# A change to a kernel

A Trainium2 kernel in raw Bass. Each change is traced through the code before it is run; then its result is given, and at the end why.

## The inputs

From the reference program:

~~~python
D_MODEL = 1024
BATCH = 1
SEQ = 2048
DEPTH = 1
DEC_BATCH = 8
DEC_SEQ = 8
PAST_LEN = 8192
PAGE_SIZE = 128
PLE_DIM = 256
NORM_EPS = 1e-6
GLA_HEADS = 4
GLA_DK = D_MODEL // 2 // GLA_HEADS
GLA_DV = D_MODEL // GLA_HEADS
GLA_KEY = GLA_HEADS * GLA_DK
GLA_VAL = GLA_HEADS * GLA_DV
GLA_LOWRANK = 16
GLA_TAU = 16.0
GLA_CHUNK = 64
DIL_GROUPS = ((128, 1), (512, 4), (2048, 16))
DIL_HEADS = 4
DIL_HD = 128
DIL_WIDTH = DIL_HEADS * DIL_HD
DIL_QKV = len(DIL_GROUPS) * DIL_WIDTH
IN_SPLITS = (GLA_KEY, GLA_KEY, GLA_VAL, GLA_VAL, GLA_LOWRANK,
             DIL_QKV, DIL_QKV, DIL_QKV, DIL_WIDTH, D_MODEL, D_MODEL)
IN_WIDTH = sum(IN_SPLITS)
kernel_name = "gla_dilated_window_gated_hybrid_step"
_drawn_inputs = setup_inputs
def setup_inputs(seed: int = 0) -> dict:
    key = jax.random.key(seed)
    ks = jax.random.split(key, 24)
    f32 = jnp.float32
    nrm = lambda k, shape, sc: jax.random.normal(k, shape, f32) * sc
    buf_len = [min(w, PAST_LEN) for (w, _) in DIL_GROUPS]
    return {
        "x_prompt": nrm(ks[0], (BATCH, SEQ, D_MODEL), 1.0),
        "x_sample": nrm(ks[1], (DEC_BATCH, DEC_SEQ, D_MODEL), 1.0),
        "state_gla": nrm(ks[2], (DEPTH, DEC_BATCH, GLA_HEADS, GLA_DK, GLA_DV), 1.0),
        "cache_kv_w128": nrm(ks[3], (DEPTH, DEC_BATCH, buf_len[0], 2, DIL_HEADS, DIL_HD), 1.0),
        "cache_kv_w512": nrm(ks[4], (DEPTH, DEC_BATCH, buf_len[1], 2, DIL_HEADS, DIL_HD), 1.0),
        "cache_kv_w2048": nrm(ks[5], (DEPTH, DEC_BATCH, buf_len[2], 2, DIL_HEADS, DIL_HD), 1.0),
        "p_prompt": nrm(ks[6], (DEPTH, BATCH, SEQ, PLE_DIM), 1.0),
        "p_sample": nrm(ks[7], (DEPTH, DEC_BATCH, DEC_SEQ, PLE_DIM), 1.0),
        "g_pre": 1.0 + nrm(ks[8], (DEPTH, D_MODEL), 0.02),
        "g_post": 1.0 + nrm(ks[9], (DEPTH, D_MODEL), 0.02),
        "w_in": nrm(ks[10], (DEPTH, D_MODEL, IN_WIDTH), D_MODEL ** -0.5),
        "w_gla_lr": nrm(ks[11], (DEPTH, GLA_LOWRANK, GLA_KEY), GLA_LOWRANK ** -0.5),
        "b_gla_lr": nrm(ks[12], (DEPTH, GLA_KEY), 0.02),
        "g_gla_norm": 1.0 + nrm(ks[13], (DEPTH, GLA_VAL), 0.02),
        "w_gla_branch": nrm(ks[14], (DEPTH, GLA_VAL, D_MODEL), GLA_VAL ** -0.5),
        "w_dil_branch": nrm(ks[15], (DEPTH, DIL_WIDTH, D_MODEL), DIL_WIDTH ** -0.5),
        "w_out": nrm(ks[16], (DEPTH, D_MODEL, D_MODEL), D_MODEL ** -0.5),
        "w_ple_proj": nrm(ks[17], (DEPTH, PLE_DIM, D_MODEL), PLE_DIM ** -0.5),
        "w_ple_gate": nrm(ks[18], (DEPTH, D_MODEL, D_MODEL), D_MODEL ** -0.5),
    }
def setup_inputs(seed=0):
    import zlib
    import numpy as np
    out = dict(_drawn_inputs(seed))
    spreads = {}
    factors = {'g_post': 4.255, 'b_gla_lr': 6.569, 'g_gla_norm': 4.157}
    for name, (base, spread) in spreads.items():
        noise = np.random.default_rng([zlib.crc32(name.encode()), seed]).standard_normal(out[name].shape)
        drawn = base * np.exp(spread * noise) if base else spread * noise
        out[name] = __import__('jax').numpy.asarray(drawn.astype(out[name].dtype))
    for name, factor in factors.items():
        out[name] = (out[name] * factor).astype(out[name].dtype)
    return out
~~~

## The kernel

This version passes the check below. Parts that the changes do not touch are left out, as marked.

~~~python
from contextlib import ExitStack
import numpy as np
import concourse.bass as bass
from concourse import mybir
F32 = mybir.dt.float32
F16 = mybir.dt.float16
ALU = mybir.AluOpType
ACT = mybir.ActivationFunctionType
AX_X = mybir.AxisListType.X
P = 128
BANK = 512
D_MODEL = 1024
SEQ = 2048
DEC_BATCH = 8
DEC_SEQ = 8
SAMPLES = DEC_BATCH * DEC_SEQ
TOKENS = SEQ + SAMPLES
# ... lines 18 to 20 left out
HEADS = 4
GLA_DK = 128
GLA_DV = 256
GLA_KEY = HEADS * GLA_DK
GLA_VAL = HEADS * GLA_DV
LOWRANK = 16
GLA_TAU = 16.0
GLA_CHUNK = 64
HD = 128
# ... lines 30 to 38 left out
U_GQ = 0
U_GK = GLA_KEY
U_GV = 2 * GLA_KEY
# ... lines 42 to 48 left out
U_WIDTH = U_GB + D_MODEL
COLUMN_TILES = U_WIDTH // BANK
PIECE = 2
PIECES = K_TILES // PIECE
W_SCALE = 64.0
START = 1
def apart(eng):
    eng.nop(nofuse=True)
class Core:
    def __init__(self, nc):
        self.nc = nc
# ... lines 60 to 63 left out
    def bind(self, ctx, prefix=""):
        nc = self.nc
        sems = []
        ctx.callback(self.clear, sems)
        def sb(name, shape, dt=F32):
            return ctx.enter_context(nc.sbuf_tensor(prefix + name, shape, dt))
        def sem(name, start=START):
            sems.append(nc.alloc_semaphore(name=prefix + name))
            if start:
                nc.gpsimd.sem_inc(sems[-1], start)
            return sems[-1]
        def banks(name):
            return [ctx.enter_context(nc.psum_tensor(f"{prefix}{name}{b}", [P, BANK], F32)) for b in range(8)]
        return sb, sem, banks
def normalize_inputs(core, x_prompt, x_sample, g_pre, w_view, raw, raw_loaded, identity, xn_hi, xn_lo):
    nc = core.nc
    with ExitStack() as ctx:
        sb, sem, banks = core.bind(ctx)
# ... lines 82 to 96 left out
        scaled = sem("scaled")
# ... lines 98 to 105 left out
        def wait(eng, sem, n):
            if n > 0:
                eng.wait_ge(sem, START + n)
# ... lines 109 to 138 left out
        def _(act):
# ... lines 140 to 149 left out
            for i, (tiles, rows) in enumerate(GROUPS_X):
# ... lines 151 to 153 left out
                for k in range(K_TILES):
                    act.wait_ge(turned_ready, START + i * K_TILES + k + 1)
                    act.activation(xn_hi[:, k, i * BANK:i * BANK + n], turned[k][:, :n], ACT.Copy,
                                   scale=g[:, k:k + 1]).then_inc(hi_ready, 1)
        @block.vector
        def _(dve):
            def scale(i):
                tiles, rows = GROUPS_X[i]
                dve.wait_ge(rstd_ready, START + i + 1)
                for t in range(tiles):
                    dve.tensor_scalar(x[i % 2][:rows, t, :], x[i % 2][:rows, t, :], rstd[i % 2][:rows, t:t + 1], None,
                                      ALU.mult).then_inc(scaled, 1)
            scale(0)
            dve.wait_ge(g_loaded, START + 16)
            for i, (tiles, rows) in enumerate(GROUPS_X):
# ... lines 169 to 171 left out
                for k in range(K_TILES):
                    dve.wait_ge(hi_ready, START + i * K_TILES + k + 1)
                    dve.scalar_tensor_tensor(out=xn_lo[:, k, i * BANK:i * BANK + n], in0=turned[k][:, :n],
                                             scalar=g[:, k:k + 1], in1=xn_hi[:, k, i * BANK:i * BANK + n],
                                             op0=ALU.mult, op1=ALU.subtract).then_inc(lo_ready, 1)
        @block.tensor
        def _(pe):
            pe.wait_ge(ident_ready, START + 1)
            for i, (tiles, rows) in enumerate(GROUPS_X):
                pe.wait_ge(scaled, START + i * TILES + tiles)
                for k in range(K_TILES):
                    wait(pe, lo_ready, (i - 1) * K_TILES + k + 1)
                    for t in range(tiles):
                        last = pe.transpose(turned[k][:, t * P:t * P + rows], x[i % 2][:rows, t, k * P:(k + 1) * P],
                                            identity[:rows, :rows])
                    last.then_inc(turned_ready, 1)
def window_mask():
    i, j = np.arange(SPAN)[:, None], np.arange(SPAN)[None, :]
    before = np.where(j >= i, 0.0, MASKED)
    own = np.where(j <= i, 0.0, MASKED)
    return np.concatenate([before, own], axis=1).astype(np.float32)
# ... lines 193 to 198 stand in the diff
    return np.broadcast_to(row.reshape(1, -1), (P, HEADS * halves * C)).copy()
CACHE_BLOCKS = [(g, r) for g, (_, dil) in enumerate(WINDOWS) for r in range(min(dil, DEC_SEQ))]
N_CACHE = len(CACHE_BLOCKS)
N_BLOCKS = N_CACHE + 1
NEW_KEYS = GROUPS * DEC_SEQ
KEYS = N_CACHE * P + NEW_KEYS
QUAD = 32
PER_BANK = BANK // P
SCORE_BANKS = -(-N_BLOCKS // PER_BANK)
def sample_mask():
    mask = np.full((P, KEYS), MASKED, np.float32)
    for t in range(DEC_SEQ):
        one = np.full(KEYS, MASKED, np.float32)
# ... lines 212 to 215 left out
        for g, (window, dil) in enumerate(WINDOWS):
            back = t - np.arange(DEC_SEQ)
            one[N_CACHE * P + g * DEC_SEQ:][:DEC_SEQ][(back >= 0) & (back % dil == 0)] = 0.0
        mask[t::QUAD] = one
    return mask
SLOTS = 2
TILE_SLOTS = TOKEN_TILES * SLOTS
ORDER = ([U_GQ, U_GK, U_GV, U_GV + BANK]
         + [column + g * WIDTH for g in range(GROUPS) for column in (U_DQ, U_DK, U_DV)]
# ... lines 225 to 233 stand in the diff
CUT_SLOT, CUT_PERIOD = 170, 10
def wait(eng, sem, n):
    if n > 0:
        eng.wait_ge(sem, n)
class Stores:
    def __init__(self, sem):
        self.stored = [[sem(f"stored{e}{s}", start=0) for s in range(2)] for e in range(2)]
    def wait_tiles(self, eng, tiles):
        for e in range(2):
            for s in range(2):
                n = sum(1 for m in range(tiles * TOKEN_TILES) if m % 2 == e and m // 2 % 2 == s)
                wait(eng, self.stored[e][s], n * 16)
class Gla:
    def __init__(self, core, bind, bank, U, row0, C, halves, steps, period, state_in, state_out, L, w_lr, b_lr, causal, starts,
                 identity, OA, name):
        sb, sem = bind
        self.U, self.row0, self.C, self.halves, self.steps, self.period = U, row0, C, halves, steps, period
        self.state_in, self.state_out, self.L, self.w_lr, self.b_lr = state_in, state_out, L, w_lr, b_lr
        self.causal, self.starts, self.identity, self.OA = causal, starts, identity, OA
# ... lines 253 to 255 left out
        self.qk = [sb(f"qk{s}", [T, 2 * GLA_KEY]) for s in range(2)]
        self.v = [sb(f"v{s}", [T, GLA_VAL]) for s in range(2)]
        self.z = sb("z", wide)
        self.log_a = sb("log_a", wide)
        self.decay = sb("decay", wide)
        self.grow = sb("grow", wide)
        self.to_end = sb("to_end", wide)
        self.shrink, self.end_decay = self.decay, self.to_end
        self.q_in = [sb(f"q_in{s}", wide) for s in range(2)]
        self.k_inv = sb("k_inv", wide)
        self.k_end = sb("k_end", wide)
        self.q_late = sb("q_late", [P, HEADS, C])
        self.k_early = sb("k_early", [P, HEADS, C])
        self.carry = [sb(f"carry{s}", [P, HEADS]) for s in range(2)]
        self.att = [sb(f"att{s}", [T, HEADS, T]) for s in range(2)]
        self.k_endT = [sb(f"k_endT{s}", [T, HEADS, P]) for s in range(2)]
        self.o = [sb(f"o{s}", [T, GLA_VAL]) for s in range(2)]
        self.state = [sb(f"state{s}", [P, HEADS, GLA_DV]) for s in range(2)]
        self.new_state = [self.state[1], self.state[0]] if self.carried else [sb(f"new_state{s}", [P, HEADS, GLA_DV]) for s in range(2)]
        self.lowrank = sb("lowrank", [LOWRANK + 1, steps * T])
        self.decay_w = sb("decay_w", [LOWRANK + 1, GLA_KEY])
        self.causal_sb = sb("causal_sb", [T, HEADS, T])
        self.starts_sb = sb("starts_sb", [P, HEADS * T])
        self.Z = self.KE = bank[0]
        self.Q = self.ATT = bank[1]
        self.K = bank[2]
        self.S = [bank[2], bank[1]]
        self.O = [bank[3], bank[4]]
        def one(x):
            return sem(f"{name}_{x}", start=0)
        def two(x):
            return [one(f"{x}{s}") for s in range(2)]
        self.const_loaded = one("const_loaded")
        self.decay_loaded = one("decay_loaded")
        self.zeroed = one("zeroed")
        self.qk_loaded, self.v_loaded, self.state_loaded = two("qk_loaded"), two("v_loaded"), two("state_loaded")
        self.o_stored, self.state_stored = two("o_stored"), two("state_stored")
        self.z_made = one("z_made")
        self.qk_turned = one("qk_turned")
        self.z_abs_ready = one("z_abs_ready")
        self.z_exp_ready = one("z_exp_ready")
        self.z_log_ready = one("z_log_ready")
        self.log_a_ready = one("log_a_ready")
        self.decay_ready = one("decay_ready")
        self.to_end_ready = one("to_end_ready")
        self.grow_ready = one("grow_ready")
        self.end_ready = one("end_ready")
        self.shrink_ready = one("shrink_ready")
        self.crossing_ready = one("crossing_ready")
        self.scaled = one("scaled")
        self.att_made = one("att_made")
        self.k_end_turned = one("k_end_turned")
        self.att_kept = one("att_kept")
        self.k_end_kept = one("k_end_kept")
        self.products = one("products")
        self.state_ready = one("state_ready")
        self.o_made = one("o_made")
        self.o_kept = one("o_kept")
    def parts(self, r):
        p = self.period
        def step(offset):
            c, at = divmod(r - offset, p)
            return c if at == 0 and 0 <= c < self.steps else None
        return step(0), step(1), step(p - 1), step(p)
    def rows(self, c):
        return slice(self.row0 + c * self.T, self.row0 + (c + 1) * self.T)
    def flat(self, tile):
        return tile[:, :, :, :].rearrange("p h b c -> p (h b c)") if len(tile.shape) == 4 else tile[:, :, :].rearrange("p h c -> p (h c)")
    def part(self, bank, half):
        return bank[:, :HEADS * self.T].rearrange("p (h b c) -> p h b c", h=HEADS, b=self.halves)[:, :, half, :]
    def done(self, eng):
        n = self.steps
        wait(eng, self.state_ready, n)
        for s in range(2):
            wait(eng, self.o_stored[s], n // 2 * 16)
        if self.carried:
            wait(eng, self.state_stored[0], 16)
        else:
            for s in range(2):
                wait(eng, self.state_stored[s], n // 2 * 16)
    def load(self, q, c):
        s = c % 2
        wait(q, self.qk_turned, c - 1)
        q.dma_start(self.qk[s][:, :], self.U[self.rows(c), U_GQ:U_GQ + 2 * GLA_KEY]).then_inc(self.qk_loaded[s], 16)
        wait(q, self.o_made, c - 1)
        q.dma_start(self.v[s][:, :], self.U[self.rows(c), U_GV:U_GV + GLA_VAL]).then_inc(self.v_loaded[s], 16)
        if not self.carried:
            wait(q, self.state_ready, c - 1)
            q.dma_start(self.state[s][:, :, :], self.state_in[c].rearrange("h d e -> d h e")).then_inc(self.state_loaded[s], 16)
# ... lines 345 to 351 left out
    def queue(self, q, r):
# ... lines 353 to 357 left out
        c, at = divmod(r - 2 + p, p)
        if at == 0 and 1 <= c < self.steps:
            self.load(q, c)
        c, at = divmod(r - p - 1, p)
# ... lines 362 to 427 left out
    def scalar(self, act, r):
        decays, prepare, attend, finish = self.parts(r)
        T, flat = self.T, self.flat
# ... lines 431 to 459 left out
    def start(self, dve):
        for s in range(2):
            dve.memset(self.att[s][:, :, :], 0.0).then_inc(self.zeroed, 1)
        if self.carried:
            dve.memset(self.state[0][:, :, :], 0.0).then_inc(self.zeroed, 1)
        dve.wait_ge(self.zeroed, 3 if self.carried else 2)
        dve.wait_ge(self.const_loaded, 32)
    def vector(self, dve, r):
        decays, prepare, attend, finish = self.parts(r)
        T, C, halves, flat, part, wide = self.T, self.C, self.halves, self.flat, self.part, self.wide
# ... lines 470 to 478 left out
        if finish is not None:
            c, s = finish, finish % 2
            dve.wait_ge(self.products, c + 1)
            if self.carried:
                wait(dve, self.o_made, c)
            else:
                dve.wait_ge(self.state_loaded[s], 16 * (c // 2) + 16)
                wait(dve, self.state_stored[s], 16 * (c // 2))
# ... lines 487 to 491 left out
            last.then_inc(self.state_ready, 1)
        if decays is not None:
            c = decays
            dve.wait_ge(self.z_log_ready, c + 1)
            dve.scalar_tensor_tensor(out=flat(self.log_a), in0=self.Z[:, :HEADS * T], scalar=0.0, in1=flat(self.z),
                                     op0=ALU.min, op1=ALU.subtract).then_inc(self.log_a_ready, 1)
        if prepare is not None:
            c, s = prepare, prepare % 2
            grow, end_decay, decay, to_end = self.grow, self.end_decay, self.decay, self.to_end
            dve.wait_ge(self.log_a_ready, c + 1)
            dve.tensor_tensor_scan(flat(decay), self.starts_sb[:, :], flat(self.log_a), 0.0,
                                   ALU.mult, ALU.add).then_inc(self.decay_ready, 1)
            dve.wait_ge(self.decay_ready, c + 1)
            dve.tensor_tensor(to_end[:, :, :, :], decay[:, :, :, C - 1:C].to_broadcast(wide), decay[:, :, :, :],
                              ALU.subtract).then_inc(self.to_end_ready, 1)
            dve.wait_ge(self.qk_turned, c + 1)
            dve.wait_ge(self.grow_ready, c + 1)
            wait(dve, self.o_made, c - 1)
            wait(dve, self.att_made, c)
            wait(dve, self.k_end_turned, c)
            scale = GLA_DK ** -0.5
            if halves == 2:
                dve.scalar_tensor_tensor(out=self.q_late[:, :, :], in0=part(self.Q, 1), scalar=scale, in1=grow[:, :, 1, :],
                                         op0=ALU.mult, op1=ALU.mult).then_inc(self.crossing_ready, 1)
            dve.scalar_tensor_tensor(out=self.q_in[s][:, :, 0, :], in0=part(self.Q, 0), scalar=scale, in1=grow[:, :, 0, :],
                                     op0=ALU.mult, op1=ALU.mult)
            dve.wait_ge(self.end_ready, c + 1)
            dve.tensor_tensor(self.k_end[:, :, halves - 1, :], part(self.K, halves - 1), end_decay[:, :, halves - 1, :], ALU.mult)
            ends = [grow[:, :, b, C - 1:C] for b in range(halves)]
            if halves == 2:
                dve.tensor_tensor(self.k_early[:, :, :], part(self.K, 0), end_decay[:, :, 0, :], ALU.mult).then_inc(self.crossing_ready, 1)
                dve.wait_ge(self.crossing_ready, c * 2 + 2)
                dve.tensor_tensor(self.q_in[s][:, :, 1, :], self.q_late[:, :, :], ends[0].to_broadcast([P, HEADS, C]), ALU.mult)
                dve.tensor_tensor(self.k_end[:, :, 0, :], self.k_early[:, :, :], ends[1].to_broadcast([P, HEADS, C]), ALU.mult)
                dve.tensor_tensor(self.carry[s][:, :].unsqueeze(2), ends[0], ends[1], ALU.mult)
            else:
# ... lines 528 to 533 stand in the diff
        sb, sem = bind
        self.U, self.mask_in, self.identity, self.OG = U, mask_in, identity, OG
        self.q = [sb(f"q{s}", [P, BLOCKS, HD]) for s in range(2)]
        self.k = [sb(f"k{s}", [P, BLOCKS, HD]) for s in range(2)]
        self.v = [sb(f"v{s}", [P, BLOCKS, HD]) for s in range(2)]
        self.qT = [sb(f"qT{s}", [P, P]) for s in range(2)]
        self.kT = sb("kT", [P, BLOCKS, P])
# ... lines 541 to 547 left out
        def one(x):
            return sem(f"win_{x}", start=0)
        self.mask_loaded = one("mask_loaded")
        self.qk_loaded = [one(f"qk_loaded{s}") for s in range(2)]
        self.v_loaded = [one(f"v_loaded{s}") for s in range(2)]
# ... lines 553 to 577 left out
    def load(self, q, g, h):
        s, n = h % 2, g * HEADS + h
        wait(q, self.turned, (n - 1) * BLOCKS)
        for tile, column in ((self.q, U_DQ), (self.k, U_DK)):
            at = column + g * WIDTH + h * HD
            for src, dst in self.pieces(self.U[0:SEQ, at:at + HD], tile[s][:, :, :], g):
                q.dma_start(dst, src).then_inc(self.qk_loaded[s], 16)
# ... lines 585 to 587 left out
        at = U_DV + g * WIDTH + h * HD
        for src, dst in self.pieces(self.U[0:SEQ, at:at + HD], self.v[s][:, :, :], g):
            q.dma_start(dst, src).then_inc(self.v_loaded[s], 16)
    def queue(self, q, g, r):
# ... lines 592 to 596 left out
        h, at = divmod(r - 6 + BLOCKS, BLOCKS)
# ... lines 598 to 600 left out
        h, at = divmod(r - 5 - BLOCKS, BLOCKS)
# ... lines 602 to 607 left out
    def done(self, eng):
        wait(eng, self.summed, GROUPS * self.STEPS)
        for h in range(HEADS - 2, HEADS):
            wait(eng, self.stored[h % 2], self.moved(GROUPS - 1, h, 1))
# ... lines 612 to 647 left out
    def scalar(self, act, g, r):
        if 0 <= r < self.STEPS:
            n, h, b, _, dil = self.at(g, r)
            act.wait_ge(self.turned, n + 1)
            wait(act, self.scored, n - 1)
            act.activation(self.qT[n % 2][:, :], self.TURN[:, 0:P], ACT.Copy)
            act.activation(self.kT[:, b, :], self.TURN[:, P:2 * P], ACT.Copy).then_inc(self.turned_kept, 1)
        if 2 <= r < self.STEPS + 2:
            n, h, b, a, _ = self.at(g, r - 2)
            act.wait_ge(self.top_ready, n + 1)
            wait(act, self.prob_turned, n - 1)
            result = self.result[h % 2]
            act.activation(self.prob[n % 2][:, a:, :], self.score[n % 2][:, a:, :], ACT.Exp, scale=SCALE,
                           bias=result[:, b, HD:HD + 1], accum_out=result[:, b, HD + 1:HD + 2]).then_inc(self.weighed, 1)
# ... lines 662 to 686 left out
class Samples:
    K_PIECES = [(0, 0, 1), (1, 0, 4), (2, 0, 4), (2, 4, 8)]
    def __init__(self, bind, bank, U, caches, mask_in, identity, OG):
        sb, sem = bind
        self.U, self.caches, self.mask_in, self.identity, self.OG = U, caches, mask_in, identity, OG
# ... lines 692 to 707 left out
        def one(x):
            return sem(f"sw_{x}", start=0)
        self.mask_loaded = one("mask_loaded")
        self.zeroed = one("zeroed")
        self.q_loaded = one("q_loaded")
        self.k_loaded = [one(f"k_loaded{p}") for p in range(len(self.K_PIECES) + 1)]
        self.v_loaded = one("v_loaded")
# ... lines 715 to 726 left out
        self.o_kept = one("o_kept")
        self.o_stored = [one(f"o_stored{s}") for s in range(2)]
# ... lines 729 to 744 left out
        rows = slice(SEQ + c * DEC_SEQ, SEQ + (c + 1) * DEC_SEQ)
        q.dma_start(self.q[:, :], self.U[rows, U_DQ:U_DQ + GROUPS * WIDTH]).then_inc(self.q_loaded, 16)
    def load_new(self, q, c, tile, column, sem):
        rows = slice(SEQ + c * DEC_SEQ, SEQ + (c + 1) * DEC_SEQ)
# ... lines 749 to 764 left out
    def queue(self, q, r):
        last = len(self.K_PIECES)
# ... lines 767 to 787 left out
    def done(self, eng):
        for s in range(2):
            wait(eng, self.o_stored[s], DEC_BATCH // 2 * HEADS * 16)
# ... lines 791 to 854 left out
    def scalar(self, act, r):
        c, u = divmod(r, SAMPLE_PERIOD)
        if not 0 <= c < DEC_BATCH:
            return
        for n in self.turned(u):
            act.wait_ge(self.k_turned, c * N_BLOCKS + n + 1)
            wait(act, self.block_scored, c * N_BLOCKS + n - 1)
            keys = P if n < N_CACHE else NEW_KEYS
            act.activation(self.kT[n % 2][:, :, :keys], self.KT[n % 2][:, :].rearrange("p (h k) -> p h k", h=HEADS)[:, :, :keys],
                           ACT.Copy).then_inc(self.k_kept, 1)
        if u == 8:
            act.wait_ge(self.top_ready, c + 1)
            result = self.result[c % 2]
            act.activation(self.prob[:, :], self.prob[:, :], ACT.Exp, scale=SCALE, bias=result[:, HD:HD + 1],
                           accum_out=result[:, HD + 1:HD + 2]).then_inc(self.weighed, 1)
    def start(self, dve):
        dve.memset(self.qT[:, :, :], 0.0).then_inc(self.zeroed, 1)
        dve.wait_ge(self.zeroed, 1)
        dve.wait_ge(self.mask_loaded, 16)
# ... lines 874 to 909 left out
class Cutter:
    def __init__(self, bind, weights, g_gla, cut_hi, cut_lo):
        sb, sem = bind
# ... lines 913 to 918 left out
        def one(x):
            return sem(f"cut_{x}", start=0)
# ... lines 921 to 932 left out
    def queue(self, sp, r):
        i = self.at(r + 5)
        if i is not None:
            wait(sp, self.lo_cut, i)
            _, view, k = self.slices[i]
            sp.dma_start(self.raw[:, :], view[:, k, :]).then_inc(self.loaded, 16)
        i = self.at(r - 1)
        if i is not None:
            sp.wait_ge(self.lo_cut, i + 1)
            sp.dma_start(self.cut_hi[:, i, :], self.hi[:, :]).then_inc(self.stored, 16)
            sp.dma_start(self.cut_lo[:, i, :], self.lo[:, :]).then_inc(self.stored, 16)
    def done(self, eng):
        wait(eng, self.stored, 32 * len(self.slices))
    def scalar(self, act, r):
        i = self.at(r)
        if i is not None:
            if i == 0:
                act.wait_ge(self.gains_ready, 1)
            act.wait_ge(self.loaded, 16 * (i + 1))
            wait(act, self.stored, 32 * i)
            act.activation(self.hi[:, :], self.raw[:, :], ACT.Copy, scale=self.gain(i)).then_inc(self.hi_cut, 1)
    def vector(self, dve, r):
        i = self.at(r)
        if i is not None:
            dve.wait_ge(self.hi_cut, i + 1)
            dve.scalar_tensor_tensor(out=self.lo[:, :], in0=self.raw[:, :], scalar=self.gain(i), in1=self.hi[:, :],
                                     op0=ALU.mult, op1=ALU.subtract).then_inc(self.lo_cut, 1)
    def start(self, pool):
        with pool.bass.allow_non_contiguous_dma(reason="gains, once"):
            pool.dma_start(self.gains[:, :], self.g_gla[0].rearrange("(k p) -> p k", p=P)).then_inc(self.gains_loaded, 16)
        pool.wait_ge(self.gains_loaded, 16)
        pool.tensor_scalar(self.gains[:, :], self.gains[:, :], W_SCALE, None, ALU.mult).then_inc(self.gains_ready, 1)
def project_and_attend(core, a, w_view, raw, raw_loaded, xn_hi, xn_lo, U, L, OG, OA, cut_hi, cut_lo, weights, identity, outs):
    nc = core.nc
    state_prompt, state_sample = outs[2:4]
    kv_prompt, kv_sample = outs[4:7], outs[7:10]
    caches = [a["cache_kv_w128"], a["cache_kv_w512"], a["cache_kv_w2048"]]
    with ExitStack() as ctx:
        sb, sem, banks = core.bind(ctx)
# ... lines 972 to 974 left out
        bank = banks("out")
        out, side = bank[0:3], bank[3:8]
        with ExitStack() as region:
            samples = Samples((core.bind(region)[0], sem), side, U, caches, a["sample_mask"], identity, OG)
        with ExitStack() as region:
            cutter = Cutter((core.bind(region)[0], sem), weights, a["g_gla_norm"], cut_hi, cut_lo)
            with ExitStack() as part:
                early = core.bind(part)[0]
                glr = early("glr", [P, K_TILES, LOWRANK])
                glr_hi = early("glr_hi", [P, K_TILES, LOWRANK], F16)
                glr_lo = early("glr_lo", [P, K_TILES, LOWRANK], F16)
                lowrank = early("lowrank", [LOWRANK + 1, TOKENS])
                empty = early("empty", [SAMPLES, (GROUPS - 1) * HEADS, HD + 2])
            with ExitStack() as part:
# ... lines 989 to 997 stand in the diff
        stored = stores.stored
        glr_loaded = sem("glr_loaded", start=0)
        lowrank_stored = sem("lowrank_stored", start=0)
        ones_ready = sem("ones_ready", start=0)
        empty_ready = sem("empty_ready", start=0)
        empty_stored = sem("empty_stored", start=0)
# ... lines 1004 to 1072 left out
        def _(pool):
# ... lines 1074 to 1091 left out
            for q in range(ALL_SLOTS):
# ... lines 1093 to 1098 left out
                done = (n - 1 - GLA_TILES) // 3
# ... lines 1100 to 1113 left out
        def cut_lo_piece(dve, i):
            n, p = divmod(i, PIECES)
            part = slice(p * PIECE, (p + 1) * PIECE)
# ... lines 1117 to 1147 left out
        def _(dve):
            dve.wait_ge(glr_loaded, 16)
            dve.wait_ge(glr_cut, 1)
            dve.scalar_tensor_tensor(out=glr_lo[:, :, :], in0=glr[:, :, :], scalar=W_SCALE, in1=glr_hi[:, :, :],
                                     op0=ALU.mult, op1=ALU.subtract).then_inc(glr_cut, 1)
# ... lines 1153 to 1155 left out
            for c in range(LOWRANK_CHUNKS):
                n = min(BANK, TOKENS - c * BANK)
                dve.wait_ge(glr_made, c + 1)
                dve.tensor_scalar(lowrank[0:LOWRANK, c * BANK:c * BANK + n], bank[c][0:LOWRANK, :n], 1.0 / W_SCALE, None,
                                  ALU.mult).then_inc(glr_kept, 1)
            for q in range(ALL_SLOTS):
                m, half = divmod(q, SLOTS)
                n, t = divmod(m, TOKEN_TILES)
                if n < COLUMN_TILES:
# ... lines 1165 to 1167 left out
                    if half == 1 and m % 2 == 1:
                        move_out(dve, m, lambda o, x: dve.tensor_scalar(o, x, 1.0 / W_SCALE, None, ALU.mult))
                cutter.vector(dve, q - CUT_SLOT)
                if q == GLA_SLOT - 1:
                    dve.wait_ge(lowrank_stored, 16)
                    dve.wait_ge(empty_stored, 16)
                    prompt_gla.start(dve)
# ... lines 1175 to 1183 stand in the diff
                    samples.start(dve)
                samples.vector(dve, q - SAMPLE_SLOT)
        @block.tensor
        def _(pe):
            pe.wait_ge(glr_cut, 2)
            for c in range(LOWRANK_CHUNKS):
                n = min(BANK, TOKENS - c * BANK)
# ... lines 1191 to 1217 left out
def mix_outputs(core, U, OG, OA, x_prompt, x_sample, p_prompt, p_sample, cut_hi, cut_lo, first, slices, g_post, identity, y_prompt, y_sample):
    nc = core.nc
    with ExitStack() as ctx:
        sb, sem, banks = core.bind(ctx, "mix_")
# ... lines 1222 to 1247 left out
        bank = banks("mix")
# ... lines 1249 to 1305 left out
        def _(sp):
# ... lines 1307 to 1321 left out
            def step(j, slots, early_rows, late_rows):
                for s in slots:
                    if s in early_rows:
                        sp.wait_ge(turned, START + chunk(j, "z", s, Z_CHUNKS - 1) + 1)
                        early(j + 2, s, early_rows[s])
                    sp.wait_ge(y_ready[s], START + j + 1)
                    if isinstance(j, int) and j == PAIRS:
                        sp.dma_start(y_sample.rearrange("b t d -> (b t) d"), x[s][:SAMPLES, :]).then_inc(y_stored[s], 16)
                    else:
                        sp.dma_start(y_prompt[0, tile_rows(2 * j + s), :], x[s][:, :]).then_inc(y_stored[s], 16)
                    if s in late_rows:
                        sp.wait_ge(y_stored[s], START + (j + 1) * 16)
                        late(j + 1, s, late_rows[s])
# ... lines 1335 to 1349 left out
        def _(pool):
# ... lines 1351 to 1362 left out
            def step(j, slots, rows, next_slots, next_rows):
                def link(instruction, s, step):
                    instruction.then_inc(m_step[s], 1)
                    pool.wait_ge(m_step[s], START + j * 3 + step)
                for s in next_slots:
                    norm_a(j + 1, s, next_rows)
                for s in slots:
                    pool.wait_ge(mean_m_ready[s], START + (j + 1) * 2)
                    link(pool.tensor_tensor(mean_m[s][:rows, 0:1], mean_m[s][:rows, 0:1], mean_m[s][:rows, 1:2], ALU.add), s, 1)
                    apart(pool)
                    link(pool.tensor_scalar(mean_m[s][:rows, 0:1], mean_m[s][:rows, 0:1], NORM_EPS, None, ALU.add), s, 2)
                    pool.wait_ge(h_ready[s], START + j)
                    link(pool.tensor_tensor(rstd_m[s][:rows, :], mean_m[s][:rows, 0:1], power[:rows, 0:1], ALU.pow), s, 3)
                    apart(pool)
                    pool.tensor_scalar(rstd_m[s][:rows, :], rstd_m[s][:rows, :], 1.0 / W_SCALE, None, ALU.mult).then_inc(rstd_m_ready[s], 1)
            iterations(pool, before, step)
        @block.scalar
        def _(act):
            for name in first:
                part = slice(first[name], first[name] + slices[name])
# ... lines 1383 to 1411 left out
            def step(j, slots, rows, next_slots, next_rows):
# ... lines 1413 to 1429 left out
                def gate(s):
                    act.wait_ge(gate_made[s], START + j + 1)
                    act.wait_ge(h_ready[s], START + j + 1)
                    for n in range(2):
                        act.activation(gb[s][:rows, n * BANK:(n + 1) * BANK], GATE[s][n][:rows, :], ACT.Sigmoid,
                                       scale=1.0 / W_SCALE).then_inc(gate_ready[s], 1)
# ... lines 1436 to 1455 left out
        def _(dve):
# ... lines 1457 to 1464 left out
            def prepare(q, s, rows):
                done = [0]
# ... lines 1467 to 1486 left out
                flat = share[s][:rows, :, :].rearrange("p g h -> p (g h)")
# ... lines 1488 to 1509 left out
            def step(j, slots, rows, next_slots, next_rows):
                def merge(s):
                    dve.wait_ge(y_made[s], START + j + 1)
                    dve.wait_ge(gates_ready[s], START + (j + 1) * 2)
                    for n in range(2):
                        part = slice(n * BANK, (n + 1) * BANK)
# ... lines 1516 to 1525 left out
                def add_out(s):
                    dve.wait_ge(rstd_m_ready[s], START + j + 1)
                    for n in range(2):
                        part = slice(n * BANK, (n + 1) * BANK)
# ... lines 1530 to 1534 left out
                def add_ple(s):
                    dve.wait_ge(proj_made[s], START + j + 1)
                    dve.wait_ge(gate_ready[s], START + (j + 1) * 2)
                    for n in range(2):
                        part = slice(n * BANK, (n + 1) * BANK)
# ... lines 1540 to 1568 left out
        def _(pe):
            def turn(j, stage, s, n, blocks, rows):
# ... lines 1571 to 1599 left out
            def step(j, slots, rows, next_slots, next_rows):
# ... lines 1601 to 1648 left out
def build(nc, a, outs):
# ... lines 1650 to 1654 left out
    U = nc.dram_tensor("U", (TOKENS, U_WIDTH), F32).ap()
    OG = nc.dram_tensor("OG", (TOKENS, GROUPS, HEADS * (HD + 2)), F32).ap()
    OA = nc.dram_tensor("OA", (TOKENS, GLA_VAL), F32).ap()
    L = nc.dram_tensor("L", (LOWRANK + 1, TOKENS), F32).ap()
    cut_hi = nc.dram_tensor("CUT_HI", (P, sum(slices.values()), D_MODEL), F16).ap()
    cut_lo = nc.dram_tensor("CUT_LO", (P, sum(slices.values()), D_MODEL), F16).ap()
    core = Core(nc)
    with ExitStack() as whole:
        sb, _, _ = core.bind(whole)
        identity = sb("identity", [P, P])
        with ExitStack() as until_projected:
            sb, sem, _ = core.bind(until_projected)
            xn_hi = sb("xn_hi", [P, K_TILES, TOKENS], F16)
            xn_lo = sb("xn_lo", [P, K_TILES, TOKENS], F16)
            raw = [sb(f"raw{s}", [P, PIECE, BANK]) for s in range(2)]
            raw_loaded = [sem(f"raw_loaded{s}", start=0) for s in range(2)]
            w_view = a["w_in"][0].rearrange("(k p) n -> p k n", p=P)
            normalize_inputs(core, a["x_prompt"], a["x_sample"], a["g_pre"], w_view, raw, raw_loaded, identity, xn_hi, xn_lo)
            project_and_attend(core, a, w_view, raw, raw_loaded, xn_hi, xn_lo, U, L, OG, OA, cut_hi, cut_lo, weights, identity, outs)
        mix_outputs(core, U, OG, OA, a["x_prompt"], a["x_sample"], a["p_prompt"], a["p_sample"], cut_hi, cut_lo, first, slices,
# ... lines 1675 to 1682 stand in the diff
_OUTS = [(1, SEQ, D_MODEL), (DEC_BATCH, DEC_SEQ, D_MODEL), (1, 1, HEADS, GLA_DK, GLA_DV),
         (1, DEC_BATCH, HEADS, GLA_DK, GLA_DV)] \
    + [(1, 1, w, 2, HEADS, HD) for w, _ in WINDOWS] + [(1, DEC_BATCH, w, 2, HEADS, HD) for w, _ in WINDOWS]
def kernel(**inputs):
    import concourse.bacc as _bacc
    from concourse.bass_utils import run_bass_kernel_spmd as _run
# ... lines 1689 to 1694 left out
    outs = [nc.dram_tensor(f"out_{i}", shape, F32, kind="ExternalOutput").ap() for i, shape in enumerate(_OUTS)]
# ... lines 1696 to 1698 left out
~~~

## The check

Each version is built for the chip and then run in the instruction-level simulator with its race detector on. The run must end, and the outputs must be finite and agree with the reference within bounds. A version can fail by a data race, a semaphore race, a deadlock, NaN or inf, wrong values, a read of memory that it has not written, or a refusal by the build. The simulator fills memory that was never written with NaN and refuses most reads of bytes that still belong to an earlier tile.

## Change 1, to the kernel above

~~~diff
--- before.py
+++ after.py
@@ -193,6 +193,11 @@
 def causal_mask(T):
     one = (np.arange(T)[:, None] <= np.arange(T)[None, :]).astype(np.float32)
     return np.tile(one, (1, HEADS))
+def causal_quarters():
+    one = np.zeros((P, P), np.float32)
+    for at in range(0, P, QUAD):
+        one[at:at + DEC_SEQ, at:at + DEC_SEQ] = np.arange(DEC_SEQ)[:, None] <= np.arange(DEC_SEQ)[None, :]
+    return np.tile(one, (1, HEADS))
 def scan_starts(C, halves):
     row = np.ones((HEADS * halves, C), np.float32)
     row[:, 0] = 0.0
@@ -225,9 +230,9 @@
          + [U_GG, U_GG + BANK, U_DG, U_GA, U_GA + BANK, U_GB, U_GB + BANK])
 GLA_TILES = 4
 GLA_SLOT, GLA_PERIOD = GLA_TILES * TILE_SLOTS + 4, 6
-GLA_SAMPLE_SLOT, GLA_SAMPLE_PERIOD = 246, 4
-WINDOW_SLOTS = [290, 364, 450]
-SAMPLE_SLOT, SAMPLE_PERIOD = 528, 15
+GLA_SAMPLE_SLOT = 246
+WINDOW_SLOTS = [274, 348, 450]
+SAMPLE_SLOT, SAMPLE_PERIOD = 526, 15
 SHIFT_PIECES = ((128, 1), (512, 2), (2048, 8))
 SHIFTS = DEC_BATCH * sum(n for _, n in SHIFT_PIECES) * 16
 ALL_SLOTS = max(COLUMN_TILES * TILE_SLOTS, SAMPLE_SLOT + DEC_BATCH * SAMPLE_PERIOD + 2)
@@ -528,6 +533,220 @@
                 dve.tensor_copy(self.carry[s][:, :].unsqueeze(2), ends[0])
             dve.wait_ge(self.shrink_ready, c + 1)
             dve.tensor_tensor(flat(self.k_inv), self.K[:, :HEADS * T], flat(self.shrink), ALU.mult).then_inc(self.scaled, 1)
+class SampleGla:
+    SETS = DEC_BATCH // 4
+    STEPS = SETS * HEADS
+    FIRST = 5
+    LAST = FIRST + 2 * STEPS
+    def __init__(self, bind, bank, U, state_in, state_out, L, w_lr, b_lr, causal, starts, identity, OA):
+        sb, sem = bind
+        self.U, self.state_in, self.state_out, self.L, self.w_lr, self.b_lr = U, state_in, state_out, L, w_lr, b_lr
+        self.causal, self.starts, self.identity, self.OA = causal, starts, identity, OA
+        tokens = [P, HEADS, DEC_BATCH, DEC_SEQ]
+        self.turn = sb("turn", [P, self.STEPS, P])
+        self.qk = self.turn[:SAMPLES, :, :].rearrange("p n c -> p (n c)")
+        self.v = sb("v", [P, self.SETS, GLA_VAL])
+        self.z = sb("z", tokens)
+        self.log_a = sb("log_a", tokens)
+        self.decay = sb("decay", tokens)
+        self.grow = sb("grow", tokens)
+        self.to_end = sb("to_end", tokens)
+        self.q_in = sb("q_in", [P, HEADS, self.SETS * P])
+        self.k_inv = sb("k_inv", [P, HEADS, self.SETS * P])
+        self.k_end = sb("k_end", [P, HEADS, self.SETS * P])
+        self.carry = sb("carry", [P, HEADS, DEC_BATCH])
+        self.att = sb("att", [P, self.SETS, HEADS * P])
+        self.o = sb("o", [P, GLA_VAL])
+        self.state = sb("state", [P, DEC_BATCH, HEADS, GLA_DV])
+        self.lowrank = sb("lowrank", [LOWRANK + 1, SAMPLES])
+        self.decay_w = sb("decay_w", [LOWRANK + 1, GLA_KEY])
+        self.causal_sb = sb("causal_sb", [P, HEADS * P])
+        self.starts_sb = sb("starts_sb", [P, HEADS * SAMPLES])
+        self.Z, self.QK = bank[0], bank[1]
+        self.ATT, self.KE = bank[0:2], bank[2:4]
+        self.S = [bank[0:2], bank[2:4]]
+        self.O = [bank[4][:, s * GLA_DV:(s + 1) * GLA_DV] for s in range(2)]
+        def one(x):
+            return sem(f"sample_{x}", start=0)
+        self.const_loaded = one("const_loaded")
+        self.decay_loaded = one("decay_loaded")
+        self.zeroed = one("zeroed")
+        self.qk_loaded, self.v_loaded = one("qk_loaded"), one("v_loaded")
+        self.state_loaded = [one(f"state_loaded{s}") for s in range(self.SETS)]
+        self.o_stored, self.state_stored = one("o_stored"), one("state_stored")
+        self.z_made = one("z_made")
+        self.qk_turned = one("qk_turned")
+        self.z_abs_ready = one("z_abs_ready")
+        self.z_exp_ready = one("z_exp_ready")
+        self.z_log_ready = one("z_log_ready")
+        self.log_a_ready = one("log_a_ready")
+        self.decay_ready = one("decay_ready")
+        self.to_end_ready = one("to_end_ready")
+        self.grow_ready = one("grow_ready")
+        self.end_ready = one("end_ready")
+        self.shrink_ready = one("shrink_ready")
+        self.scaled = one("scaled")
+        self.att_made = one("att_made")
+        self.k_end_turned = one("k_end_turned")
+        self.att_kept = one("att_kept")
+        self.k_end_kept = one("k_end_kept")
+        self.products = one("products")
+        self.state_ready = one("state_ready")
+        self.o_made = one("o_made")
+        self.o_kept = one("o_kept")
+    def step(self, r):
+        i, at = divmod(r - self.FIRST, 2)
+        return i if at == 0 and 0 <= i < self.STEPS else None
+    def flat(self, tile):
+        return tile[:, :, :, :].rearrange("p h b t -> p (h b t)")
+    def places(self, tile):
+        return tile[:, :, :].rearrange("p h (b x) -> p h b x", x=QUAD)[:, :, :, :DEC_SEQ]
+    def rows(self, b):
+        return slice(SEQ + b * DEC_SEQ, SEQ + (b + 1) * DEC_SEQ)
+    def done(self, eng):
+        wait(eng, self.state_ready, self.STEPS)
+        wait(eng, self.o_stored, DEC_BATCH * 16)
+        wait(eng, self.state_stored, DEC_BATCH * 16)
+    def load(self, pool):
+        pool.dma_start(self.qk, self.U[SEQ:TOKENS, U_GQ:U_GQ + 2 * GLA_KEY]).then_inc(self.qk_loaded, 16)
+        pool.dma_start(self.lowrank[:, :], self.L[:, SEQ:TOKENS]).then_inc(self.decay_loaded, 16)
+        pool.dma_start(self.decay_w[0:LOWRANK, :], self.w_lr[0]).then_inc(self.decay_loaded, 16)
+        pool.dma_start(self.decay_w[LOWRANK:LOWRANK + 1, :], self.b_lr).then_inc(self.decay_loaded, 16)
+        pool.dma_start(self.starts_sb[:, :], self.starts).then_inc(self.const_loaded, 16)
+        pool.dma_start(self.causal_sb[:, :], self.causal).then_inc(self.const_loaded, 16)
+        for tile in (self.q_in, self.k_inv, self.k_end, self.v, self.att):
+            pool.memset(tile[:, :, :], 0.0).then_inc(self.zeroed, 1)
+        pool.wait_ge(self.zeroed, 5)
+        for b in range(DEC_BATCH):
+            at = b % 4 * QUAD
+            pool.dma_start(self.v[at:at + DEC_SEQ, b // 4, :], self.U[self.rows(b), U_GV:U_GV + GLA_VAL]).then_inc(self.v_loaded, 16)
+        for b in range(DEC_BATCH):
+            pool.dma_start(self.state[:, b, :, :], self.state_in[b].rearrange("h d e -> d h e")).then_inc(self.state_loaded[b // 4], 16)
+    def queue(self, pool, r):
+        if r == -6:
+            self.load(pool)
+        i = self.step(r - 1)
+        if i is not None and i % HEADS == HEADS - 1:
+            s = i // HEADS
+            pool.wait_ge(self.o_kept, i + 1)
+            for b in range(4 * s, 4 * s + 4):
+                at = b % 4 * QUAD
+                pool.dma_start(self.OA[self.rows(b), :], self.o[at:at + DEC_SEQ, :]).then_inc(self.o_stored, 16)
+            pool.wait_ge(self.state_ready, i + 1)
+            for b in range(4 * s, 4 * s + 4):
+                pool.dma_start(self.state_out[b].rearrange("h d e -> d h e"), self.state[:, b, :, :]).then_inc(self.state_stored, 16)
+    def tensor(self, pe, r):
+        if r == 0:
+            pe.wait_ge(self.decay_loaded, 48)
+            for h in range(HEADS):
+                last = pe.matmul(self.Z[:, h * SAMPLES:(h + 1) * SAMPLES], self.decay_w[:, h * P:(h + 1) * P], self.lowrank[:, :],
+                                 start=True, stop=True)
+            last.then_inc(self.z_made, 1)
+            pe.wait_ge(self.qk_loaded, 16)
+            for n in range(2 * HEADS):
+                last = pe.transpose(self.QK[:, n * SAMPLES:(n + 1) * SAMPLES], self.qk[:, n * P:(n + 1) * P], self.identity[:SAMPLES, :SAMPLES])
+            last.then_inc(self.qk_turned, 1)
+        if r == 3:
+            pe.wait_ge(self.scaled, 1)
+            for n in range(self.STEPS):
+                s, h = divmod(n, HEADS)
+                last = pe.transpose(self.KE[s][:, h * P:(h + 1) * P], self.k_end[:, h, s * P:(s + 1) * P], self.identity[:, :])
+            last.then_inc(self.k_end_turned, 1)
+            for n in range(self.STEPS):
+                s, h = divmod(n, HEADS)
+                last = pe.matmul(self.ATT[s][:, h * P:(h + 1) * P], self.k_inv[:, h, s * P:(s + 1) * P], self.q_in[:, h, s * P:(s + 1) * P],
+                                 start=True, stop=True)
+            last.then_inc(self.att_made, 1)
+        i = self.step(r)
+        if i is not None:
+            s, h = divmod(i, HEADS)
+            if i == 0:
+                pe.wait_ge(self.v_loaded, DEC_BATCH * 16)
+                pe.wait_ge(self.k_end_kept, self.SETS)
+                pe.wait_ge(self.att_kept, self.SETS)
+            if h == 0:
+                pe.wait_ge(self.state_loaded[s], 4 * 16)
+            wait(pe, self.o_kept, i - 1)
+            out, dv = self.O[i % 2], slice(h * GLA_DV, (h + 1) * GLA_DV)
+            pe.matmul(out, self.att[:, s, h * P:(h + 1) * P], self.v[:, s, dv], start=True, stop=False)
+            for q in range(4):
+                b, at = 4 * s + q, q * QUAD
+                last = pe.matmul(out[at:at + DEC_SEQ, :], self.q_in[:, h, b * QUAD:b * QUAD + DEC_SEQ], self.state[:, b, h, :],
+                                 start=False, stop=True)
+            last.then_inc(self.o_made, 1)
+            wait(pe, self.state_ready, i - 1)
+            for q in range(4):
+                at = q * QUAD
+                last = pe.matmul(self.S[i % 2][q // 2][:, q % 2 * GLA_DV:(q % 2 + 1) * GLA_DV], self.turn[at:at + DEC_SEQ, i, :],
+                                 self.v[at:at + DEC_SEQ, s, dv], start=True, stop=True)
+            last.then_inc(self.products, 1)
+    def scalar(self, act, r):
+        flat = self.flat
+        if r == 0:
+            act.wait_ge(self.z_made, 1)
+            act.activation(flat(self.z), self.Z[:, :HEADS * SAMPLES], ACT.Abs).then_inc(self.z_abs_ready, 1)
+            act.wait_ge(self.z_abs_ready, 1)
+            act.activation(flat(self.z), flat(self.z), ACT.Exp, scale=-1.0).then_inc(self.z_exp_ready, 1)
+            act.wait_ge(self.z_exp_ready, 1)
+            act.activation(flat(self.z), flat(self.z), ACT.Ln, bias=1.0).then_inc(self.z_log_ready, 1)
+        if r == 1:
+            act.wait_ge(self.decay_ready, 1)
+            act.activation(flat(self.grow), flat(self.decay), ACT.Exp, scale=1.0 / GLA_TAU).then_inc(self.grow_ready, 1)
+            act.wait_ge(self.to_end_ready, 1)
+            act.activation(flat(self.to_end), flat(self.to_end), ACT.Exp, scale=1.0 / GLA_TAU).then_inc(self.end_ready, 1)
+            act.wait_ge(self.grow_ready, 1)
+            act.activation(flat(self.decay), flat(self.decay), ACT.Exp, scale=-1.0 / GLA_TAU).then_inc(self.shrink_ready, 1)
+        if r == 3:
+            act.wait_ge(self.k_end_turned, 1)
+            act.wait_ge(self.qk_turned, 1)
+            for s in range(self.SETS):
+                act.activation(self.turn[:, s * HEADS:(s + 1) * HEADS, :].rearrange("p n c -> p (n c)"), self.KE[s][:, :],
+                               ACT.Copy).then_inc(self.k_end_kept, 1)
+        i = self.step(r)
+        if i is not None:
+            s, h = divmod(i, HEADS)
+            act.wait_ge(self.o_made, i + 1)
+            if h == 0:
+                wait(act, self.o_stored, s * 4 * 16)
+            act.activation(self.o[:, h * GLA_DV:(h + 1) * GLA_DV], self.O[i % 2], ACT.Copy).then_inc(self.o_kept, 1)
+    def vector(self, dve, r):
+        flat = self.flat
+        if r == 0:
+            dve.wait_ge(self.const_loaded, 32)
+            dve.wait_ge(self.z_log_ready, 1)
+            dve.scalar_tensor_tensor(out=flat(self.log_a), in0=self.Z[:, :HEADS * SAMPLES], scalar=0.0, in1=flat(self.z),
+                                     op0=ALU.min, op1=ALU.subtract).then_inc(self.log_a_ready, 1)
+            dve.wait_ge(self.log_a_ready, 1)
+            dve.tensor_tensor_scan(flat(self.decay), self.starts_sb[:, :], flat(self.log_a), 0.0, ALU.mult, ALU.add).then_inc(self.decay_ready, 1)
+            dve.wait_ge(self.decay_ready, 1)
+            dve.tensor_tensor(self.to_end[:, :, :, :], self.decay[:, :, :, DEC_SEQ - 1:DEC_SEQ].to_broadcast([P, HEADS, DEC_BATCH, DEC_SEQ]),
+                              self.decay[:, :, :, :], ALU.subtract).then_inc(self.to_end_ready, 1)
+        if r == 1:
+            q, k = (self.QK[:, n * HEADS * SAMPLES:(n + 1) * HEADS * SAMPLES].rearrange("p (h b t) -> p h b t", h=HEADS, t=DEC_SEQ) for n in range(2))
+            dve.wait_ge(self.zeroed, 5)
+            dve.wait_ge(self.qk_turned, 1)
+            dve.wait_ge(self.grow_ready, 1)
+            dve.scalar_tensor_tensor(out=self.places(self.q_in), in0=q, scalar=GLA_DK ** -0.5, in1=self.grow[:, :, :, :],
+                                     op0=ALU.mult, op1=ALU.mult)
+            dve.tensor_copy(self.carry[:, :, :].unsqueeze(3), self.grow[:, :, :, DEC_SEQ - 1:DEC_SEQ])
+            dve.wait_ge(self.end_ready, 1)
+            dve.tensor_tensor(self.places(self.k_end), k, self.to_end[:, :, :, :], ALU.mult)
+            dve.wait_ge(self.shrink_ready, 1)
+            dve.tensor_tensor(self.places(self.k_inv), k, self.decay[:, :, :, :], ALU.mult).then_inc(self.scaled, 1)
+        if r == 3:
+            dve.wait_ge(self.att_made, 1)
+            for s in range(self.SETS):
+                dve.copy_predicated(self.att[:, s, :], self.causal_sb[:, :].bitcast(mybir.dt.int32), self.ATT[s][:, :]).then_inc(self.att_kept, 1)
+        i = self.step(r)
+        if i is not None:
+            s, h = divmod(i, HEADS)
+            dve.wait_ge(self.o_made, i + 1)
+            dve.wait_ge(self.products, i + 1)
+            for q in range(4):
+                b = 4 * s + q
+                last = dve.scalar_tensor_tensor(out=self.state[:, b, h, :], in0=self.state[:, b, h, :], scalar=self.carry[:, h, b:b + 1],
+                                                in1=self.S[i % 2][q // 2][:, q % 2 * GLA_DV:(q % 2 + 1) * GLA_DV], op0=ALU.mult, op1=ALU.add)
+            last.then_inc(self.state_ready, 1)
 class Windows:
     STEPS = HEADS * BLOCKS
     def __init__(self, bind, bank, U, mask_in, identity, OG):
@@ -989,9 +1208,8 @@
                 prompt_gla = Gla(core, (core.bind(part, "prompt_")[0], sem), side, U, 0, GLA_CHUNK, 2, SEQ // (2 * GLA_CHUNK), GLA_PERIOD, None,
                                  state_prompt[0], L, a["w_gla_lr"], a["b_gla_lr"], a["causal_prompt"], a["starts_prompt"], identity, OA, "prompt")
             with ExitStack() as part:
-                sample_gla = Gla(core, (core.bind(part, "sample_")[0], sem), side, U, SEQ, DEC_SEQ, 1, DEC_BATCH, GLA_SAMPLE_PERIOD,
-                                 a["state_gla"][0], state_sample[0], L, a["w_gla_lr"], a["b_gla_lr"], a["causal_sample"],
-                                 a["starts_sample"], identity, OA, "sample")
+                sample_gla = SampleGla((core.bind(part, "sample_")[0], sem), side, U, a["state_gla"][0], state_sample[0], L,
+                                       a["w_gla_lr"], a["b_gla_lr"], a["causal_sample"], a["starts_sample"], identity, OA)
             with ExitStack() as part:
                 windows = Windows((core.bind(part)[0], sem), side, U, a["window_mask"], identity, OG)
         stores = Stores(sem)
@@ -1175,9 +1393,6 @@
                 prompt_gla.vector(dve, q - GLA_SLOT)
                 for g in range(GROUPS):
                     windows.vector(dve, g, q - WINDOW_SLOTS[g])
-                if q == GLA_SAMPLE_SLOT - 1:
-                    prompt_gla.done(dve)
-                    sample_gla.start(dve)
                 sample_gla.vector(dve, q - GLA_SAMPLE_SLOT)
                 if q == SAMPLE_SLOT - 2:
                     windows.done(dve)
@@ -1675,8 +1890,8 @@
                     a["g_post"], identity, y_prompt, y_sample)
 def constants():
     return {"window_mask": window_mask(), "sample_mask": sample_mask(),
-            "causal_prompt": causal_mask(2 * GLA_CHUNK), "causal_sample": causal_mask(DEC_SEQ),
-            "starts_prompt": scan_starts(GLA_CHUNK, 2), "starts_sample": scan_starts(DEC_SEQ, 1)}
+            "causal_prompt": causal_mask(2 * GLA_CHUNK), "causal_sample": causal_quarters(),
+            "starts_prompt": scan_starts(GLA_CHUNK, 2), "starts_sample": scan_starts(DEC_SEQ, DEC_BATCH)}
 _INS = ["x_prompt", "x_sample", "state_gla", "cache_kv_w128", "cache_kv_w512", "cache_kv_w2048", "p_prompt", "p_sample",
         "g_pre", "g_post", "w_in", "w_gla_lr", "b_gla_lr", "g_gla_norm", "w_gla_branch", "w_dil_branch", "w_out",
         "w_ple_proj", "w_ple_gate"]
~~~

### Trace

1. The hunks in order.
- `causal_quarters()`: a [128, 512] mask with four 8×8 triangles at partitions 0, 32, 64, 96.
- Slot constants: `GLA_SAMPLE_PERIOD` is removed, `WINDOW_SLOTS` becomes 274, 348, 450, `SAMPLE_SLOT` 526.
- Class `SampleGla`: new SBUF tiles (`turn`, `v`, `q_in`, `k_inv`, `k_end`, `att`, `o`, `state` and others), semaphores `sample_*`, banks `side[0..4]` as Z, QK, ATT, KE, S, O. STEPS = 8, steps at r = 5, 7, …, 19.
- The constructor call swaps `Gla` for `SampleGla`.
- The DVE program loses `prompt_gla.done(dve)` and `sample_gla.start(dve)`.
- `constants()`: `causal_quarters()` and `scan_starts(8, 8)`, shape [128, 256].

2. Removed names and constants. A remaining use of `GLA_SAMPLE_PERIOD` or of a method such as `start` would lie in the lines left out. `starts_sb` is [128, 256], `causal_sb` [128, 512]; both match their constants.

3. SBUF space per partition of `SampleGla`: turn 4096, v 8192, five token tiles 5120, q_in/k_inv/k_end 12288, carry 128, att 4096, o 4096, state 32768, lowrank 256, decay_w 2048, causal 2048, starts 1024 = 76160 bytes. The prompt `Gla` in the sibling scope holds qk 8192, v 8192, nine wide tiles 18432, q_late and k_early 2048, att 4096, k_endT 4096, o 8192, state 8192, lowrank 8192, decay_w, causal, starts 6144, about 75800. Growth is a few hundred bytes at most; the total cannot be formed.

4. Reuse of the prompt's bytes. The `with ExitStack() as part` scopes are siblings, so `SampleGla` may sit on the prompt tiles. Does `load(pool)` at r = -6 (slot 240) overwrite live data? The prompt's last `finish` is at r = 6 + 15·6 = 96, slot 140 + 96 = 236 with `TOKEN_TILES` = 17. `load` itself holds no wait on the prompt, nor on the stores into `U` or `L`. The Pool program around the call is left out, so this is undecided. The removed `prompt_gla.done(dve)` guarded the DVE memsets, which moved to Pool. The first DVE write, `log_a`, follows `const_loaded` 32, hence whatever Pool waited on.

5. Banks at r = 0. PE writes `Z` (side 0) after `decay_loaded` 48, three DMAs of 16. The prompt's last use of side 0 and 1 is ordered through that same Pool chain. ACT reads `Z` after `z_made`; DVE reads `Z` after `z_log_ready`, when ACT is done with it. Eight transposes of 64 columns fill QK exactly, 512 columns.

6. r = 1. `q_in`, `k_end`, `k_inv` are zeroed by Pool, and `dve.wait_ge(self.zeroed, 5)` precedes the writes. `places` gives [128, 4, 8, 8], as do `q` and `k`. ACT overwrites `decay` in place after `to_end_ready` and `grow_ready`, its two readers. Only the last DVE instruction increments `scaled`; the Trainium skill, "PSUM — Partial Sum Buffer", states that the VectorE queue is strict FIFO.

7. r = 3. ATT[0] and ATT[1] overwrite Z and QK. `pe.wait_ge(self.scaled, 1)` follows the last DVE read of QK and of Z. ACT copies KE into `turn`, which aliases `qk`; `act.wait_ge(self.qk_turned, 1)` closes that. `att` is zeroed before `copy_predicated`, and `v` is zeroed before its DMAs by `pool.wait_ge(self.zeroed, 5)`.

8. S banks against earlier readers. At i = 0 PE waits `k_end_kept` 2 and `att_kept` 2, so side 0 to 3 are free. Step i writes S[i % 2] after `wait(pe, self.state_ready, i - 1)`: i = 2 waits 1 (step 0, same banks), i = 7 waits 6 (step 5). That pairing holds.

9. The four product matmuls of one step. `self.turn[at:at + DEC_SEQ, i, :]` starts at partitions 0, 32, 64, 96 with K = 8, so these are four row tiles. q = 0 and q = 1 both write bank `S[i % 2][0]`, columns 0:256 and 256:512, on all 128 partitions; q = 2 and q = 3 share `S[i % 2][1]`. No semaphore lies between them. The Trainium skill, "PSUM — Partial Sum Buffer", states that different row tiles must not access one bank at once, that software has to synchronise them, and that such writes raise the collision error. Is anything between q = 0 and q = 1? Nothing: this is an unordered same-bank pair, first at i = 0.

10. The O bank. `self.O = [bank[4][:, s * GLA_DV:(s + 1) * GLA_DV] for s in range(2)]` puts both buffers in side 4: columns 0:256 and 256:512. PE before writing: `wait(pe, self.o_kept, i - 1)`. ACT: `act.wait_ge(self.o_made, i + 1)`, then copies `self.O[i % 2]` and increments `o_kept`.
- i = 0: PE has no wait, writes O[0], `o_made` = 1; ACT reads O[0].
- i = 1: the argument is 0, and `wait` emits nothing for n = 0. PE writes O[1] on all four quadrants. Its waits in step 0 were the loads, `k_end_kept` 2 and `att_kept` 2; `state_ready` with -1 was skipped.
- i = 4: waits `o_kept` 3, steps 0 to 2, while ACT may read step 3 in O[1].
- i = 7: waits 6; step 6's read is open.
Does another chain order ACT's copy of step 0 before PE's step 1? `state_ready` comes from DVE, which never waits on `o_kept`. The projection's own waits between slots are left out; the printed lines hold no such edge. The same skill page states that two engines on one bank and quadrant collide even at disjoint columns. A TensorE write and a ScalarE read of side 4 are unordered at every step from i = 1.

11. Accumulation in O. The first matmul has `start=True` over 128 partitions and 256 columns and sets the bits; the four `start=False` matmuls add on partitions 0:8, 32:40, 64:72, 96:104. They carry `stop=True` after one another, each on its own quadrant. The next `start=True` clears bits only, and the earlier group is finished by then in PE order. Values come out right. Start partition 96 is a legal tile position by the tensor engine rules.

12. State and stores. PE reads `state[:, b, h, :]` before `o_made`; DVE overwrites it after `o_made` i + 1. `state_loaded[s]` is waited at its full 64. Pool stores `o` at r = 12 and 20 after `o_kept` 4 and 8; ACT at i = 4 waits `o_stored` 64, and the second four stores need `o_kept` 8, so 64 is unambiguous. `state_stored` ends at 128, as `done` expects. No cycle appears.

13. Windows start at slot 274, r = 28, beyond LAST = 21. Their wait on `sample_gla.done` is in lines left out.

14. Weighing. The arithmetic and the semaphore counts close. Two PSUM bank conflicts stand in the printed lines on every build: the row-tile pairs of step 9 at i = 0, and the TensorE write against the ScalarE read of side 4 in step 10 at i = 1. The unguarded `load` of step 4 is a further possible race. The forecast is a data race reported as a PSUM bank conflict; a pass needs an unseen projection wait to order side 4.

Verdict before the run: it fails with a data race (chance of passing: 24 in 100).

### Result

The version failed with a data race.

~~~text
PsumBankConflict: PSUM bank conflict (core 0): PE WRITE(out3) and the earlier PE WRITE(out3) both use PSUM bank 3, partitions 0-31, and nothing orders them: the earlier instruction is PE instruction #3954 and engine PE is only synchronized with PE instructions through #3924. PSUM collision: two Tensor Engine matmuls from different row tiles (stationary operands at SBUF partitions 0 and 32, tiling mode 32x128) write the same PSUM bank quadrant (partitions 0-127 and 0-127) without ordering. The PE array runs different row tiles of one tiling mode concurrently; on trn2 this is NRT error 1004 (PSUM_COLLISION) at 4 or more fp32 columns per matmul and silently wrong sums at 1-2 columns.
Prior Instruction I-13064 :  PE Matmult out=[dt.float32@out3_set:[[512, 128], [1, 256]]] in=[dt.float32@sample_v_set:[[2048, 8], [1, 256]], dt.float32@sample_turn_set:[[1024, 8], [1, 128]]] start_tensor_calc=True stop_tensor_calc=True tile_size=(32, 128) tile_position=(0, 0) 
Current Instruction I-13065 :  PE Matmult out=[dt.float32@out3_set+256:[[512, 128], [1, 256]]] in=[dt.float32@sample_v_set+65536:[[2048, 8], [1, 256]], dt.float32@sample_turn_set+32768:[[1024, 8], [1, 128]]] start_tensor_calc=True stop_tensor_calc=True tile_size=(32, 128) tile_position=(32, 0) 
~~~

## Trying a fix

Step 9 found it: I-13064 and I-13065, `turn` tiles (0, 0) and (32, 0), write `out3`, which is `side[0]`. Four row tiles need banks 0 to 3, leaving no second buffer, so PE must await `state_ready` i. Step 10's side 4 conflict needs `o_kept` i.

~~~diff
--- before.py
+++ after.py
@@ -565,5 +565,5 @@
         self.Z, self.QK = bank[0], bank[1]
         self.ATT, self.KE = bank[0:2], bank[2:4]
-        self.S = [bank[0:2], bank[2:4]]
+        self.S = bank[0:4]
         self.O = [bank[4][:, s * GLA_DV:(s + 1) * GLA_DV] for s in range(2)]
         def one(x):
@@ -667,5 +667,5 @@
             if h == 0:
                 pe.wait_ge(self.state_loaded[s], 4 * 16)
-            wait(pe, self.o_kept, i - 1)
+            wait(pe, self.o_kept, i)
             out, dv = self.O[i % 2], slice(h * GLA_DV, (h + 1) * GLA_DV)
             pe.matmul(out, self.att[:, s, h * P:(h + 1) * P], self.v[:, s, dv], start=True, stop=False)
@@ -675,8 +675,8 @@
                                  start=False, stop=True)
             last.then_inc(self.o_made, 1)
-            wait(pe, self.state_ready, i - 1)
+            wait(pe, self.state_ready, i)
             for q in range(4):
                 at = q * QUAD
-                last = pe.matmul(self.S[i % 2][q // 2][:, q % 2 * GLA_DV:(q % 2 + 1) * GLA_DV], self.turn[at:at + DEC_SEQ, i, :],
+                last = pe.matmul(self.S[q][:, :GLA_DV], self.turn[at:at + DEC_SEQ, i, :],
                                  self.v[at:at + DEC_SEQ, s, dv], start=True, stop=True)
             last.then_inc(self.products, 1)
@@ -746,5 +746,5 @@
                 b = 4 * s + q
                 last = dve.scalar_tensor_tensor(out=self.state[:, b, h, :], in0=self.state[:, b, h, :], scalar=self.carry[:, h, b:b + 1],
-                                                in1=self.S[i % 2][q // 2][:, q % 2 * GLA_DV:(q % 2 + 1) * GLA_DV], op0=ALU.mult, op1=ALU.add)
+                                                in1=self.S[q][:, :GLA_DV], op0=ALU.mult, op1=ALU.add)
             last.then_inc(self.state_ready, 1)
 class Windows:
~~~

Each row tile now has its own bank. Step i overwrites S after DVE finished step i - 1, and side 4 after ACT copied step i - 1. Both waits name earlier steps, at r - 2, so no cycle shows, and no semaphore or byte is added. The open risks are the mixed `stop` flags in O, left-out waits and the earlier `WINDOW_SLOTS`, none of which the run had reached. A pass is more likely than not. Chance of passing: 77 in 100.

The patched version passed the check.

The pass confirms that one bank per row tile, with the two waits, meets the check; the patched version was not run on a chip. It cures the fault. It gives up the overlap of a step's products with DVE's previous update. "Four row tiles need banks 0 to 3" is too strong: a wait between q = 0 and q = 1, and between q = 2 and q = 3, would keep both buffers. "None of which the run had reached" is false for O: step 0's O matmuls precede I-13064 in PE order. No run tested the `o_kept` hunk alone. The fear of left-out waits was a guess.

## Why change 1 failed

The rule comes from the Trainium skill, "PSUM — Partial Sum Buffer", and the message repeats it: different row tiles must not write one bank and quadrant at once, and software must order them. Disjoint columns do not help. With 256 columns per matmul, a chip would report error 1004. Before the change, `k_endT` held one sample from partition 0, so its products likely used one row tile, and O had `bank[3]` and `bank[4]`.

The trace in hindsight. Step 9 decided it. Step 10's "unordered at every step from i = 1" holds by the printed lines: at step i the wait for `o_kept` i - 1 leaves ACT's copy of step i - 1 open, in the other half of the same bank. No run showed that conflict. Step 14 falls short in "a pass needs an unseen projection wait to order side 4": such a wait could not separate two adjacent product matmuls. Steps 2, 4, 5 and 13 rested on left-out lines; the patched version leaves `load` unchanged, so the simulator accepts it. The build completed, which settles the space doubt of step 3.

To carry over. Where matmuls take short operands from different 32-partition starts, map each output to its PSUM bank and quadrants. Two row tiles of one tiling mode whose outputs share a quadrant need different banks, or a wait or an explicit drain between them, even at disjoint columns.
